# A change to a kernel

A Trainium2 kernel in raw Bass. Each change is traced through the code before it is run; then its result is given, and at the end why.

## The inputs

From the reference program:

~~~python
D_MODEL = 1024
BATCH = 1
SEQ = 1024
DEPTH = 1
DEC_BATCH = 1
DEC_SEQ = 1024
PAST_LEN = 128
GRID_W = 64
N_ATTN_HEADS = 8
ATTN_HEAD_DIM = 64
D_ATTN = N_ATTN_HEADS * ATTN_HEAD_DIM
WIN_ROWS_MAX = 8
WIN_COLS = 16
D_SSD = D_MODEL
SSD_HEAD_DIM = 64
N_SSD_HEADS = D_SSD // SSD_HEAD_DIM
SSD_GROUPS = 2
SSD_HEADS_PER_GROUP = N_SSD_HEADS // SSD_GROUPS
SSD_STATE = 128
SSD_CONV_W = 5
SSD_CHUNK = 128
D_XBC = D_SSD + 2 * SSD_GROUPS * SSD_STATE
DT_MIN = 1e-3
DT_MAX = 1e-1
D_MIX = D_ATTN + D_SSD
D_IN = 3 * D_ATTN + D_SSD + D_XBC + 2 * N_SSD_HEADS
D_FF = 2816
FFN_CONV_W = 3
EPS = 1e-6
kernel_name = 'hybrid_natten_ssd_encoder'
_drawn_inputs = setup_inputs
def setup_inputs(seed: int = 0) -> dict:
    key = jax.random.key(seed)
    ks = jax.random.split(key, 24)
    f32 = jnp.float32
    def nrm(k, shape, scale):
        return jax.random.normal(k, shape, f32) * scale
    def gain(k, shape):
        return 1.0 + 0.05 * jax.random.normal(k, shape, f32)
    dt0 = jnp.exp(jax.random.uniform(ks[12], (DEPTH, 2, N_SSD_HEADS), f32, math.log(DT_MIN), math.log(DT_MAX)))
    return {
        'x_prompt': nrm(ks[0], (BATCH, SEQ, D_MODEL), 1.0),
        'x_sample': nrm(ks[1], (DEC_BATCH, DEC_SEQ, D_MODEL), 1.0),
        'norm_mix_pre': gain(ks[2], (DEPTH, D_MODEL)),
        'norm_mix_post': gain(ks[3], (DEPTH, D_MODEL)),
        'w_in': nrm(ks[4], (DEPTH, D_MODEL, D_IN), D_MODEL ** -0.5),
        'attn_rpb': nrm(ks[5], (DEPTH, N_ATTN_HEADS, 2 * WIN_ROWS_MAX - 1, 2 * WIN_COLS - 1), 0.02),
        'attn_out_norm': gain(ks[6], (DEPTH, D_ATTN)),
        'ssd_conv_w': nrm(ks[7], (DEPTH, SSD_CONV_W, D_XBC), SSD_CONV_W ** -0.5),
        'ssd_conv_b': nrm(ks[8], (DEPTH, D_XBC), 0.02),
        'ssd_dt_bias': dt0 + jnp.log(-jnp.expm1(-dt0)),
        'ssd_a_log': jnp.log(jax.random.uniform(ks[9], (DEPTH, 2, N_SSD_HEADS), f32, 1.0, 16.0)),
        'ssd_d': gain(ks[10], (DEPTH, N_SSD_HEADS)),
        'ssd_norm': gain(ks[11], (DEPTH, D_SSD)),
        'w_out': nrm(ks[13], (DEPTH, D_MIX, D_MODEL), D_MIX ** -0.5),
        'norm_ffn_pre': gain(ks[14], (DEPTH, D_MODEL)),
        'norm_ffn_post': gain(ks[15], (DEPTH, D_MODEL)),
        'w_gate': nrm(ks[16], (DEPTH, D_MODEL, D_FF), D_MODEL ** -0.5),
        'w_up': nrm(ks[17], (DEPTH, D_MODEL, D_FF), D_MODEL ** -0.5),
        'ffn_conv_w': nrm(ks[18], (DEPTH, FFN_CONV_W, D_FF), FFN_CONV_W ** -0.5),
        'ffn_conv_b': nrm(ks[19], (DEPTH, D_FF), 0.02),
        'w_down': nrm(ks[20], (DEPTH, D_FF, D_MODEL), D_FF ** -0.5),
    }
def setup_inputs(seed=0):
    import zlib
    import numpy as np
    out = dict(_drawn_inputs(seed))
    spreads = {}
    factors = {'attn_rpb': 6.246, 'ssd_d': 3.333, 'ffn_conv_b': 5.063, 'ssd_conv_b': 3.192}
    for name, (base, spread) in spreads.items():
        noise = np.random.default_rng([zlib.crc32(name.encode()), seed]).standard_normal(out[name].shape)
        drawn = base * np.exp(spread * noise) if base else spread * noise
        out[name] = __import__('jax').numpy.asarray(drawn.astype(out[name].dtype))
    for name, factor in factors.items():
        out[name] = (out[name] * factor).astype(out[name].dtype)
    return out
~~~

## The kernel

This version passes the check below. Parts that the changes do not touch are left out, as marked.

~~~python
import concourse.bass as bass
from concourse import mybir
from contextlib import ExitStack
P = 128
SEQS = 2
T = 1024
D = 1024
KD = D // P
TT = T // P
HALF = 512
GRID_W, ROWS, KR, WIN_COLS = 64, 16, 8, 16
# ... lines 12 to 18 stand in the diff
FK = FF // P
EPS = 1e-6
MASKED = -1e30
# ... lines 22 to 32 left out
JOBS = [("in", 0, (0,)), ("in", 1, (0,)), ("in", 0, (1,)), ("in", 1, (1,))]
# ... lines 34 to 56 left out
UNIT_CHUNKS, UNITS_TO, RAW_OF, RAW_TO, RELEASE = [], [0], [], [0], []
# ... lines 58 to 68 left out
UNITS_W = len(UNIT_CHUNKS)
# ... lines 70 to 81 left out
H, H_LO, XBC, Q, K = 0, 8, 16, 28, 32
VK = 20
XTOK, SB, XW, ZT = 0, 8, 15, 16
B_T, C_T = XBC + 8, XBC + 10
BTOK, YBUF, SF = K, K + 2, K + 3
XT = 16
REGIONS = (8, 8, 12, 8)
# ... lines 89 to 99 left out
ZP = 8
def ahead(st):
    return UNITS_TO[j_in(X_BLOCK + 4)] + (st // 2 + 2 if st < 32 else st - 16 + 3)
PER = {"am_full": 8, "am_hi": 8, "am_lo": 8, "b_done": 7, "b_read": 7, "cb_done": TT, "cb_out": TT, "coef_exp": 2, "coef_in": 1,
# ... lines 104 to 108 left out
       "gelu_done": FK, "hi_done": NAPPLIED, "hi_split": UNITS_W, "hx_ready": TT, "in_copied": IN_BLOCKS, "ln_dt": 1, "lo_split": UNITS_W,
       "m_ready": 2 * TT, "mh_done": 2 * TT, "mix_read": TT, "mix_rt": TT, "mix_sq": TT, "mix_t": TT,
       "ml_done": 2 * TT, "norm_applied": NAPPLIED, "o2_copied": 2 * KD, "o_done": UNITS, "o_out": UNITS, "out_copied": 2 * KD,
# ... lines 112 to 123 stand in the diff
def encoder(nc, x, w_in, w_tok, w_out, w_gu, w_down, params, skip, rpb, gains, y):
    F = mybir.dt.float32
    ALU, ACT = mybir.AluOpType, mybir.ActivationFunctionType
    ctx = ExitStack()
    with ctx:
        def sb(name, shape):
            return ctx.enter_context(nc.sbuf_tensor(name, shape, F))
        def sem(name):
            return ctx.enter_context(nc.semaphore(name))
        R = mybir.dt.float32r
        def twin(name, width):
            at = -(-nc.sbuf_base // 32) * 32
# ... lines 136 to 140 left out
        class Arena:
            def __init__(self, tensors):
                self.views = [t[:, :].rearrange("p (k n) -> p k n", k=n) for t, n in zip(tensors, REGIONS)]
            def __getitem__(self, index):
# ... lines 145 to 147 left out
                base = sum(REGIONS[:i])
                assert hi <= base + REGIONS[i]
                return self.views[i][p, slice(lo - base, hi - base) if isinstance(k, slice) else k - base, n]
        arena, arena_r = Arena([f for f, _ in regions]), Arena([r for _, r in regions])
# ... lines 152 to 155 left out
        rows = sb("rows", [P, T])
        scal = sb("scal", [P, TT, 96])
        ident = sb("ident", [P, P])
# ... lines 159 to 166 left out
        skp = sb("skp", [P, SH])
# ... lines 168 to 172 left out
        nmx = sb("nmx", [P, 2])
        rsum = sb("rsum", [P, 2])
        rinv = sb("rinv", [P, 2])
        G = ctx.enter_context(nc.psum_tensor("G", [P, 4, HALF], F))
        A = ctx.enter_context(nc.psum_tensor("A", [P, 4, HALF], F))
        qb = sb("qb", [P, 2, P])
        def at(i):
            return i * T + 4 * min(max(i - 2, 0), 2)
        def t(i, n=T, o=0):
# ... lines 182 to 189 stand in the diff
            return arena_r[:, H + 4 * half + k // 2, (k % 2) * HALF:(k % 2 + 1) * HALF]
        def h_lo(k, half):
# ... lines 192 to 196 left out
        def att(k, half):
            return arena[:, Q + k, half * HALF:(half + 1) * HALF]
# ... lines 199 to 258 left out
        p0, p1, p2, p3 = G[:, 0:2, :], G[:, 2:4, :], A[:, 0:2, :], A[:, 2:4, :]
# ... lines 260 to 263 left out
        def cb(c, g):
            return rows[:, (c % 2) * 256 + g * P:(c % 2) * 256 + (g + 1) * P]
# ... lines 266 to 281 stand in the diff
        S = {n: sem(n) for n in names.split()}
        X1_LOADS = [2 + len(range(i, TT, 3)) for i in range(3)]
        w_in_sem = [S[f"w_in{i}"] for i in range(RAW_SLOTS)]
        CONSTS = 9
        block = ctx.enter_context(nc.Block())
        @block.sync
        def _(sp):
            sp.dma_start(prm[:, :], params).then_inc(S["params_in"], 16)
            sources = {"in": w_in, "tok": w_tok, "out": w_out, "outa": w_out, "outs": w_out, "gu": w_gu, "down": w_down}
            for s in range(SEQS):
                def nth(name, k):
                    return s * PER[name] + k
                def load(job):
                    kind, b, _ = JOBS[job]
                    for j, r in enumerate(range(RAW_TO[job], RAW_TO[job + 1])):
                        if kind == "seven":
# ... lines 298 to 315 left out
                sp.wait_ge(S["o_done"], nth("o_done", UNITS))
                sp.wait_ge(S["silu_done"], nth("silu_done", 12 + ZP))
                for i in range(2):
                    sp.dma_start(t_r(4 + i)[64:P], fixed_dram[:, 0:T]).then_inc(S["fixed_in"], 16)
                    sp.dma_start(t_r(6, HALF, i * HALF)[0:64], fixed_dram[:, T:T + HALF]).then_inc(S["fixed_in"], 16)
# ... lines 321 to 339 left out
        def _(pe):
            pe.wait_ge(S["const"], CONSTS)
            pe.wait_ge(S["params_in"], 16)
            for s in range(SEQS):
                def nth(name, k):
                    return s * PER[name] + k
# ... lines 346 to 428 left out
                for b in range(X_BLOCK, X_BLOCK + 4):
                    if b < X_BLOCK + 2:
                        pe.wait_ge(S["v_out"], nth("v_out", 6 + 2 * (b - X_BLOCK)))
# ... lines 432 to 434 left out
                    if b == X_BLOCK + 2:
# ... lines 436 to 438 left out
                        m.then_inc(S["scal_done"], 1)
                pe.wait_ge(S["scal_out"], nth("scal_out", 1))
                nc.tensor.matmul(A[:, 2, 0:TT * 32], last, scal[:, :, 32:64], start=True, stop=True)
                nc.tensor.matmul(A[:, 3, 0:TT * 32], first, scal[:, :, 64:96], start=True, stop=True).then_inc(S["tot_done"], 1)
# ... lines 443 to 449 left out
                def with_unit(st):
# ... lines 451 to 455 left out
                    elif st < UNITS:
                        m, k = divmod(st - 32, KD)
                        rows_unit(J_Z + m, k, in_g, z_free(m))
# ... lines 459 to 470 stand in the diff
                    if 1 <= st <= UNITS:
                        u = st - 1
                        pe.wait_ge(S["p_scaled"], nth("p_scaled", u + 1))
                        if u >= 1:
# ... lines 475 to 493 stand in the diff
                pe.wait_ge(S["pt_out"], nth("pt_out", UNITS))
                pe.wait_ge(S["silu_done"], nth("silu_done", 12))
                def turn_x(n):
                    c = TT - 1 - n
                    for part in range(3):
# ... lines 499 to 502 left out
                        for j in range(4 if part < 2 else 2):
                            m = nc.tensor.transpose(A[:, part, j * P:(j + 1) * P], arena[:, XBC + 4 * part + j, c * P:(c + 1) * P], ident[:, :])
# ... lines 505 to 512 left out
                def back_state(i):
                    pe.wait_ge(S["xw_ready"], nth("xw_ready", i + 1))
                    pe.wait_ge(S["xa_out"], nth("xa_out", 2 * i + 2))
                    if i < 2:
                        pe.wait_ge(S["z_copied"], nth("z_copied", ZP))
# ... lines 518 to 798 left out
        def _(act):
# ... lines 800 to 809 left out
            for s in range(SEQS):
                def nth(name, k):
                    return s * PER[name] + k
# ... lines 813 to 832 left out
                def turned_hi(n, gain, count):
                    half, k = divmod(n, KD)
                    act.wait_ge(S["xt_done"], nth("xt_done", count + n + 1))
                    first_part(n, h_hi(k, half), A[:, n % 4, :], col(gain, k))
                def turned_full(n):
                    half, k = divmod(n, KD)
                    act.wait_ge(S["norm_applied"], nth("norm_applied", N_FRONT + n + 1))
                    nc.scalar.mul(full(k, half), A[:, n % 4, :], col("ffn_pre", k)).then_inc(S["full_done"], 1)
# ... lines 841 to 857 left out
                act.wait_ge(S["weights_used"], nth("weights_used", 0))
# ... lines 859 to 870 left out
                def used(job):
                    split_to(uend(job) + 2)
# ... lines 873 to 879 stand in the diff
                    used(j_in(b))
                    if s and b in (2, 3):
                        tail_stats(s - 1, 2 * b)
                        tail_stats(s - 1, 2 * b + 1)
                    if b == DT_BLOCK:
                        act.wait_ge(S["y_saved"], nth("y_saved", 0))
                        nc.scalar.activation(x_, psum(b)[0:32], ACT.Identity, bias=prm[0:32, PC["dt_bias"]:PC["dt_bias"] + 1]).then_inc(S["in_copied"], 1)
                        act.wait_ge(S["exp_dt"], nth("exp_dt", 1))
                        nc.scalar.activation(u_, u_, ACT.Exp, scale=-1.0).then_inc(S["exp_dt_out"], 1)
# ... lines 889 to 894 stand in the diff
                nc.scalar.activation(u_, z_, ACT.Ln).then_inc(S["ln_dt"], 1)
                act.wait_ge(S["ln_dt"], nth("ln_dt", 1))
                nc.scalar.activation(z2, u_, ACT.Exp, scale=-1.0).then_inc(S["dt_back"], 1)
                split_to(UNITS_TO[J_V] + 8)
                act.wait_ge(S["cs_ready"], nth("cs_ready", 1))
                nc.scalar.copy(parts[0:32, :], x_).then_inc(S["cs_hi"], 1)
                split_to(UNITS_TO[J_V] + 10)
                act.wait_ge(S["q_rows"], nth("q_rows", 1))
                nc.scalar.copy(parts[64:96, :], q_).then_inc(S["q_hi"], 1)
                split_to(UNITS_TO[J_X] + 2)
                act.wait_ge(S["pads"], nth("pads", 1))
                def copy_x(j):
                    act.wait_ge(S["weights_used"], nth("weights_used", uend(j_in(X_BLOCK + j))))
                    if j >= 2:
                        act.wait_ge(S["conv_done"], nth("conv_done", j - 1))
                    nc.scalar.copy(t(2 + j % 2, T, 2), psum(X_BLOCK + j)).then_inc(S["in_copied"], 1)
                def tanh_half(i, src):
                    act.wait_ge(S["silu_done"], nth("silu_done", i))
                    nc.scalar.activation(t(4), src, ACT.Tanh).then_inc(S["tanh_done"], 1)
                def tanh_x(j):
                    act.wait_ge(S["conv_done"], nth("conv_done", j + 1))
# ... lines 916 to 925 stand in the diff
                    for p in ps:
# ... lines 927 to 929 left out
                        nc.scalar.mul(t(2 + p, T, 2), spans((p1, p0)[p]), 0.5).then_inc(S["z_copied"], 1)
# ... lines 931 to 935 left out
                act.wait_ge(S["scal_done"], nth("scal_done", 1))
# ... lines 937 to 942 left out
                for d in range(2):
                    nc.scalar.activation(scal[:, :, DTOT[d]:DTOT[d] + SH], scal[:, :, DTOT[d]:DTOT[d] + SH], ACT.Exp)
                    m = nc.scalar.activation(scal[:, :, ECS[d]:ECS[d] + SH], scal[:, :, ECS[d]:ECS[d] + SH], ACT.Exp)
                m.then_inc(S["coef_exp"], 1)
                act.wait_ge(S["coef_out"], nth("coef_out", 1))
                for d in range(2):
                    tot = A[:, 2 + d, 0:TT * 32].rearrange("p (c n) -> p c n", c=TT)[:, :, d * SH:(d + 1) * SH]
                    m = nc.scalar.activation(scal[:, :, DTOT[d]:DTOT[d] + SH], tot, ACT.Exp)
                m.then_inc(S["coef_exp"], 1)
                for st in range(UNITS + 1):
                    split_to(min(ahead(st), UNITS_TO[J_OUT]))
                    if st >= 40 and st % 8 == 0 and st < UNITS:
# ... lines 955 to 967 stand in the diff
                        copy_x(3 + st // 4)
                    if st % 4 == 0 and 4 <= st <= 36:
                        tanh_x(st // 4 + 2)
                    if st >= 40 and st % 8 in (1, 3):
                        q = 2 * ((st - 40) // 8) + st % 8 // 2
                        act.wait_ge(S["z_copied"], nth("z_copied", q + 1))
                        tanh_half(12 + q, t(2 + q % 2, T, 2))
                def square(k):
                    nc.scalar.activation(att_square(k), arena[:, Q + k, :], ACT.Square).then_inc(S["sq_done"], 1)
                for n in range(TT):
# ... lines 978 to 983 left out
                    nc.scalar.copy(arena[:, XTOK + c, 0:HALF], A[:, 0, :]).then_inc(S["xa_out"], 1)
                    act.wait_ge(S["xtok_done"], nth("xtok_done", 3 * n + 3))
                    nc.scalar.copy(arena[:, BTOK + c // 4, (c % 4) * 256:(c % 4 + 1) * 256], A[:, 2, 0:256]).then_inc(S["xa_out"], 1)
                    if n in (1, 2):
                        tanh_half(12 + 5 + n, t(1 + n, T, 2))
                    if n == 2:
                        act.wait_ge(S["o_out"], nth("o_out", UNITS))
# ... lines 991 to 993 left out
                def att_root():
                    act.wait_ge(S["sums_done"], nth("sums_done", 1))
                    nc.scalar.activation(srt[:, 0:8], A[:, 3, 0:8], ACT.Sqrt, bias=epsc[:, :], scale=1.0 / 512).then_inc(S["rt_done"], 1)
# ... lines 997 to 1000 left out
                def copy_cb(c):
# ... lines 1002 to 1004 left out
                    nc.scalar.copy(rows[:, (c % 2) * 256:(c % 2 + 1) * 256], A[:, 2 if c else 0, 0:256]).then_inc(S["cb_out"], 1)
# ... lines 1006 to 1025 left out
                def normed(c):
                    act.wait_ge(S["ri_done"], nth("ri_done", 2 + c // 4))
                    for g in range(GROUPS):
                        at = arena[:, ZT + c, g * HALF:(g + 1) * HALF]
# ... lines 1030 to 1220 left out
        def _(dve):
# ... lines 1222 to 1239 left out
            for s in range(SEQS):
                def nth(name, k):
                    return s * PER[name] + k
                tt, ts, stt = nc.vector.tensor_tensor, nc.vector.tensor_scalar, nc.vector.scalar_tensor_tensor
                rs = G[:, 2:4, :].rearrange("p a n -> p (a n)")
# ... lines 1245 to 1269 left out
                def tail_out(q, i):
                    dve.wait_ge(S["yo_rt"], q * PER["yo_rt"] + i + 1)
                    at = inverse(stat[:, 3, i:i + 1])
# ... lines 1273 to 1358 left out
                def rows_of_v(i):
                    src = G[:, (i + 2) % 4, :] if i >= 4 else A[:, i, :]
                    nc.vector.tensor_copy(arena[:, VK + i // 2, (i % 2) * HALF:(i % 2 + 1) * HALF], src).then_inc(S["v_out"], 1)
                dve.wait_ge(S["weights_used"], nth("weights_used", UNITS_TO[J_V + 1]))
# ... lines 1363 to 1367 left out
                tt(parts[96:P, :], q_, parts[64:96, :].bitcast(F), ALU.subtract).then_inc(S["parts_ready"], 1)
                split_to(UNITS_TO[J_X] + 2)
                dve.wait_ge(S["weights_used"], nth("weights_used", UNITS_TO[J_X]))
# ... lines 1371 to 1385 left out
                def silu(i, c):
                    dve.wait_ge(S["tanh_done"], nth("tanh_done", i + 1))
                    stt(c, t(4), 1.0, c, ALU.add, ALU.mult).then_inc(S["silu_done"], 1)
# ... lines 1389 to 1391 left out
                for j in range(3):
# ... lines 1393 to 1398 stand in the diff
                split_to(uend(j_in(X_BLOCK + 3)) + 2)
                silu_x(2)
                def coefs(at):
                    return scal[:, :, at:at + SH]
                dve.wait_ge(S["tot_done"], nth("tot_done", 1))
                for d in range(2):
                    m = tt(coefs(DTOT[d]), A[:, 2 + d, 0:TT * 32].rearrange("p (c n) -> p c n", c=TT)[:, :, d * SH:(d + 1) * SH],
                           coefs(ECS[d]), ALU.subtract)
                m.then_inc(S["coef_in"], 1)
                dve.wait_ge(S["coef_exp"], nth("coef_exp", 1))
# ... lines 1409 to 1428 stand in the diff
                    if 1 <= st <= 35 and st % 4:
                        conv(3 + st // 4, ((0, 1), (2, 3), (4,))[st % 4 - 1])
                    if st >= 40 and st % 8 in (2, 4):
                        q = 2 * ((st - 40) // 8) + st % 8 // 4
                        dve.wait_ge(S["z_copied"], nth("z_copied", q + 1))
                        silu(12 + q, t(2 + q % 2, T, 2))
                    if st < UNITS:
# ... lines 1436 to 1442 stand in the diff
                    dve.wait_ge(S["xtok_done"], nth("xtok_done", 3 * n + 2))
                    nc.vector.tensor_copy(arena[:, XTOK + TT - 1 - n, HALF:T], A[:, 1, :]).then_inc(S["xv_out"], 1)
                def back_sum(i):
                    c = TT - 1 - i
                    to, done = arena[:, SB + c - 1, :], spans((p0, p1)[i % 2])
                    if i:
                        dve.wait_ge(S["b_read"], nth("b_read", i))
                        after(tt(heads(to), heads(arena[:, SB + c, :]), per_head(DTOT[1], c), ALU.mult))
# ... lines 1451 to 1456 left out
                def masses(c, g):
# ... lines 1458 to 1467 left out
                    tt(t(2 * g + 1).rearrange("p (h n) -> p h n", h=GH), e.rearrange("p (h n) -> p h n", h=GH),
                       cb(c, g).unsqueeze(1).broadcast_to([P, GH, P]), ALU.mult).then_inc(S["m_ready"], 1)
                def from_behind(c):
                    dve.wait_ge(S["yib_done"], nth("yib_done", c + 1))
                    at = arena[:, SB + c, :]
                    tt(heads(at), heads(spans(p0)), per_head(ECS[1], c), ALU.mult).then_inc(S["yib_out"], 1)
                def from_ahead(c):
                    dve.wait_ge(S["yb_ready"], nth("yb_ready", c))
                    dve.wait_ge(S["yif_done"], nth("yif_done", c))
                    tt(heads(arena[:, SB + c - 1, :]), heads(spans(p3)), per_head(ECS[0], c), ALU.mult).then_inc(S["yif_out"], 1)
                def gated(c):
# ... lines 1479 to 1483 left out
                    tt(arena[:, ZT + c, :], y_, arena[:, ZT + c, :], ALU.mult).then_inc(S["u_ready"], 1)
# ... lines 1485 to 1546 left out
                def mix_out(i):
                    dve.wait_ge(S["mix_rt"], nth("mix_rt", i + 1))
                    at = inverse(stat[:, 1, i:i + 1])
# ... lines 1550 to 1560 left out
                def hx_out(i):
                    dve.wait_ge(S["x1_rt"], nth("x1_rt", i + 1))
                    at = inverse(stat[:, 2, i:i + 1])
# ... lines 1564 to 1685 left out
                for p in range(SEVEN, FK):
# ... lines 1687 to 1715 left out
                    tt(f_home(p)[:, HALF:T], banks[:, 2, :], part3, ALU.add).then_inc(S["evicted"], 1)
# ... lines 1717 to 1723 left out
                    dve.wait_ge(S["weights_used"], nth("weights_used", v + 6))
# ... lines 1725 to 1749 left out
        @block.gpsimd
        def _(pool):
            n = [0]
            def const(ins):
                n[0] += 1
                ins.then_inc(S["const"], 1)
                pool.wait_ge(S["const"], n[0])
            sel = nc.gpsimd.affine_select
            const(nc.gpsimd.memset(ones[:, :], 1.0))
            const(nc.gpsimd.memset(qb[:, :, :], 0.0))
            const(nc.gpsimd.memset(epsc[:, :], EPS))
            const(nc.gpsimd.memset(t(4), 0.0))
            const(nc.gpsimd.memset(ident[:, :], 0.0))
            const(sel(out=ident[:, :], in_=ident[:, :], compare_op=ALU.not_equal, fill=1.0, base=0, pattern=[[-1, P]], channel_multiplier=1))
# ... lines 1764 to 1769 stand in the diff
                pool.dma_start(less_dram[:, c:c + 2, :, :].rearrange("p c h n -> p (c h n)"), t(3)[0:64]).then_inc(S["fixed_saved"], 16)
# ... lines 1771 to 1781 stand in the diff
            pool.wait_ge(S["table_read"], 16 * HEADS)
            pool.dma_start(arena[:, K:K + PAIRS, 0:960], bias_dram.rearrange("a p n -> p a n")).then_inc(S["table_read"], 16)
            pool.wait_ge(S["table_read"], 16 * HEADS + 16)
            for h in range(HEADS):
                v = arena[(h % 2) * 64:(h % 2) * 64 + 64, K + h // 2, 0:960].rearrange("p (a n) -> p a n", a=15)
                sel(out=v[:, :, 0:48], in_=v[:, :, 0:48], compare_op=ALU.is_ge, fill=MASKED, base=WIN_COLS // 2,
                    pattern=[[0, 15], [1, 48]], channel_multiplier=-1).then_inc(S["table_masked"], 1)
                pool.wait_ge(S["table_masked"], 2 * h + 1)
# ... lines 1790 to 1797 stand in the diff
            def step():
                steps[0] += 1
                return steps[0]
            for s in range(SEQS):
                def nth(name, k):
                    return s * PER[name] + k
                def settled():
                    pool.sem_inc(S["settled"], 1)
# ... lines 1806 to 1823 left out
                settled()
                for a in range(8):
                    pool.dma_start(bass.AP(sums_dram.tensor, a * 8 * TT * T, [[TT * T + P, 8], [T, TT], [1, P]]),
                                   t_r(7)[a * 8:a * 8 + 8].rearrange("p (c n) -> p c n", c=TT)).then_inc(S["parts_saved"], 16)
                    pool.dma_start(bass.AP(less_dram.tensor, a * 8 * TT * HALF + a % 4 * P, [[TT * HALF, 8], [HALF, TT], [1, P]]),
# ... lines 1829 to 1836 stand in the diff
                    pool.wait_ge(S["silu_done"], nth("silu_done", 12 + q + 1))
                    settled()
# ... lines 1839 to 1872 stand in the diff
                def by_head(to, src, at, c, sem):
                    nc.gpsimd.tensor_tensor(heads(to), heads(src), per_head(at, c), ALU.mult).then_inc(S[sem], 1)
                def with_skip(c):
                    nc.gpsimd.tensor_tensor(heads(yb(c)), heads(arena[:, XTOK + c, :]), skp[:, :].unsqueeze(2).broadcast_to([P, SH, SP_]),
                                            ALU.mult).then_inc(S["pool_step"], 1)
                    pool.wait_ge(S["pool_step"], step())
                def add(c, at, sem):
                    nc.gpsimd.tensor_tensor(yb(c), yb(c), arena[:, SB + at, :], ALU.add).then_inc(S[sem], 1)
# ... lines 1881 to 1896 left out
                for c in range(TT):
# ... lines 1898 to 1903 left out
                    if c + 1 < TT:
                        if c:
                            pool.wait_ge(S["u_ready"], nth("u_ready", c))
# ... lines 1907 to 2008 left out
~~~

## The check

Each version is built for the chip and then run in the instruction-level simulator with its race detector on. The run must end, and the outputs must be finite and agree with the reference within bounds. A version can fail by a data race, a semaphore race, a deadlock, NaN or inf, wrong values, a read of memory that it has not written, or a refusal by the build. The simulator fills memory that was never written with NaN and refuses most reads of bytes that still belong to an earlier tile.

## Change 1, to the kernel above

~~~diff
--- before.py
+++ after.py
@@ -12,7 +12,13 @@
 HEADS, DH = 8, 64
 PAIRS = HEADS // 2
 UNITS = PAIRS * ROWS
-KEYS = KR * GRID_W
+QR, QC = 4, 16
+KEY_COLS = ((0, 24, 0), (8, 32, 1), (24, 32, 1), (40, 24, 2))
+KEY_ROWS = ((0, 8), (0, 11), (4, 11), (8, 8))
+TROWS = 12
+FORMS = ((0, 0, 24), (1, 8, 32), (3, 40, 24))
+TABLE_AT = (0, 2 * TROWS * 24, 2 * TROWS * (24 + 32))
+TABLE_WIDTH = 2 * TROWS * (24 + 32 + 24)
 SH, SP_, GROUPS = 16, 64, 2
 GH = SH // GROUPS
 FF = 2816
@@ -112,12 +118,19 @@
        "p_exp": UNITS, "p_scaled": UNITS, "pads": 2, "parts_ready": 1, "parts_saved": 256, "pt_done": UNITS, "pt_out": UNITS,
        "q_hi": 1, "q_ready": UNITS, "q_rows": 1, "r1_in0": 128, "r1_in1": 128, "ri_done": 3, "rows_ready": 1, "rs_done": 2, "rt_done": 3,
        "s_biased": UNITS, "s_done": UNITS, "scal_done": 1, "scal_out": 1, "sf_scaled": 6, "silu_done": 12 + ZP, "sq_done": 4,
-       "sums_done": 1,  "tanh_done": 12 + ZP, "tb_in": 16 * PAIRS, "tn_done": 2 * TT, "tot_done": 1, "u_ready": TT,
-       "un_done": TT, "usq_done": 2 * TT, "v_in": 32 * PAIRS, "v_out": TT, "v_saved": 16, "weights_used": UNITS_W,
+       "sums_done": 1,  "tanh_done": 12 + ZP, "tb_in0": 24 * PAIRS, "tb_in1": 24 * PAIRS, "tn_done": 2 * TT, "tot_done": 1, "u_ready": TT,
+       "un_done": TT, "usq_done": 2 * TT, "v_in0": 16 * PAIRS, "v_in1": 16 * PAIRS, "v_in2": 16 * PAIRS, "v_in3": 16 * PAIRS, "v_out": TT, "v_saved": 128, "weights_used": UNITS_W,
        "x1_ready": TT, "x1_rt": TT, "x1_saved": 16 * TT, "x1_sq": TT, "x_rt": 2, "x_scaled": TT, "x_sq": TT, "xa_out": 2 * TT,
        "xt_done": N_FRONT + N_FFN, "xtok_done": 3 * TT, "xv_out": TT, "xw_ready": 14, "y_saved": 16 * TT, "yb_ready": TT,
        "yd_done": 2 * TT, "yib_done": 7, "yib_out": 7, "yif_done": 7, "yif_out": 7, "yo_read": TT, "yo_ready": TT, "yo_rt": TT,
        "yo_sq": TT, "yo_t": TT, "z_back0": 16, "z_back1": 16, "z_copied": ZP, "z_saved0": 64, "z_saved1": 64}
+def unit_of(st):
+    pair_, block = divmod(st, 16)
+    return pair_, block // 4, block % 4
+def table_of(st):
+    pair_, cb, _ = unit_of(st)
+    return 3 * pair_ + KEY_COLS[cb][2]
+TABLE_ENDS = [max(st for st in range(UNITS) if table_of(st) == n) for n in range(3 * PAIRS)]
 def down_ahead(half, k):
     j = J_DOWN + half * KD
     return UNITS_TO[j - 1] + k // UC + 4 if half else UNITS_TO[j] + max(2, k // UC + 1)
@@ -182,8 +195,21 @@
             return tmp[:, at(i) + o:at(i) + o + n]
         pbuf = t(0).rearrange("p (a n) -> p a n", a=2)
         ptbuf = t(1).rearrange("p (a n) -> p a n", a=2)
-        v_even = t(6).rearrange("p (a n) -> p a n", a=8)
-        v_odd = t(7, 7 * P).rearrange("p (a n) -> p a n", a=7)
+        def v_tiles(cb):
+            return t(6 + cb // 2, HALF, (cb % 2) * HALF).rearrange("p (a n) -> p a n", a=4)
+        def in_grid(ap):
+            return ap.rearrange("p (r c) -> p r c", c=GRID_W)
+        def block_of(ap, st):
+            _, cb, rb = unit_of(st)
+            return in_grid(ap)[:, rb * QR:(rb + 1) * QR, cb * QC:(cb + 1) * QC]
+        def key_count(st):
+            _, cb, rb = unit_of(st)
+            return KEY_ROWS[rb][1] * KEY_COLS[cb][1]
+        def bias_of(st):
+            _, cb, rb = unit_of(st)
+            nc_ = KEY_COLS[cb][1]
+            o = (4, TROWS, TROWS, 0)[rb] * nc_
+            return table(table_of(st))[:, o:o + key_count(st)]
         def t_r(i, n=T, o=0):
             return tmp_r[:, at(i) + o:at(i) + o + n].bitcast(F)
         def h_hi(k, half):
@@ -266,16 +292,19 @@
         def sq_junk():
             return rows[:, HALF:T]
         gain_mix, gain_ffn, unused = t(4), t(0), t(7)
-        table = t(5, 960)
+        def table(n):
+            return rows if n % 2 else t(5)
         z_dram = nc.dram_tensor("gate_by_token", (T, D), F, kind="Internal").ap()
         x1_dram = nc.dram_tensor("x1_by_token", (T, D), F, kind="Internal").ap()
-        v_dram = nc.dram_tensor("v_by_token", (T, PAIRS * P), F, kind="Internal").ap()
+        v_dram = [nc.dram_tensor(f"v_by_token{i}", (ROWS * n, PAIRS * P), F, kind="Internal").ap() for i, (_, n, _) in enumerate(KEY_COLS)]
+        tables_dram = nc.dram_tensor("tables_by_block", (PAIRS, P, TABLE_WIDTH), F, kind="Internal").ap()
         sums_dram = nc.dram_tensor("sums_by_head", (64, TT, GH, P), F, kind="Internal").ap()
         less_dram = nc.dram_tensor("less_by_group", (64, TT, 4, P), F, kind="Internal").ap()
         fixed_dram = nc.dram_tensor("heads_of_rows", (64, T + HALF), F, kind="Internal").ap()
         pad_dram = nc.dram_tensor("padded_bias", (HEADS * 15, 127), F, kind="Internal").ap()
         f_dram = nc.dram_tensor("f_by_chunk", (F_KEPT, P, T), F, kind="Internal").ap()
         bias_dram = nc.dram_tensor("bias_tables", (PAIRS, P, 960), F, kind="Internal").ap()
+        blocks_dram = [nc.dram_tensor(f"bias_by_block{i}", (HEADS, QC, 15 * n), F, kind="Internal").ap() for i, (_, _, n) in enumerate(FORMS)]
         names = " ".join(PER) + """ params_in w_in0 w_in1 w_in2 w_in3 settled const dve_step pool_step scratch rpb_pad table_read
             table_masked table_saved fixed_made fixed_saved x_in0 x_in1 x_in2 x_in3 x_in4 x_in5 x_in6
             x_in7 x_res3 x1_in0 x1_in1 x1_in2"""
@@ -459,12 +488,13 @@
                 for st in range(UNITS + 2):
                     late = st >= 32 and (st - 32) % KD == 0
                     if st < UNITS:
-                        rs = min(max(st % ROWS - KR // 2, 0), ROWS - KR)
+                        pair_, cb, rb = unit_of(st)
+                        c0, nk, _ = KEY_COLS[cb]
+                        r0, nr = KEY_ROWS[rb]
                         pe.wait_ge(S["q_ready"], nth("q_ready", st + 1))
                         if st >= 2:
                             pe.wait_ge(S["s_biased"], nth("s_biased", st - 1))
-                        nc.tensor.matmul(A[:, st % 2, :], qb[:, st % 2, :],
-                                         arena[:, K + st // ROWS, rs * GRID_W:rs * GRID_W + KEYS],
+                        nc.tensor.matmul(A[:, st % 2, 0:nr * nk], qb[:, st % 2, :], in_grid(arena[:, K + pair_, :])[:, r0:r0 + nr, c0:c0 + nk],
                                          start=True, stop=True).then_inc(S["s_done"], 1)
                         if not late:
                             with_unit(st)
@@ -475,19 +505,24 @@
                             pe.wait_ge(S["pt_out"], nth("pt_out", u))
                         else:
                             pe.wait_ge(S["coef_exp"], nth("coef_exp", 2))
-                        for j in range(4):
-                            m = nc.tensor.transpose(A[:, 2, j * P:(j + 1) * P], pbuf[:, u % 2, j * P:(j + 1) * P], ident[:, :])
+                        _, cb, rb = unit_of(u)
+                        w = 4 * KEY_COLS[cb][1]
+                        for j in range(-(-KEY_ROWS[rb][1] // 4)):
+                            m = nc.tensor.transpose(A[0:w, 2, j * P:(j + 1) * P], pbuf[:, u % 2, j * w:(j + 1) * w], ident[:, :])
                         m.then_inc(S["pt_done"], 1)
                     if st >= 2:
                         u = st - 2
-                        rs = min(max(u % ROWS - KR // 2, 0), ROWS - KR)
+                        pair_, cb, rb = unit_of(u)
+                        r0, nr = KEY_ROWS[rb]
+                        chunks = -(-nr // 4)
                         pe.wait_ge(S["pt_out"], nth("pt_out", u + 1))
-                        pe.wait_ge(S["v_in"], nth("v_in", 32 * (u // ROWS + 1)))
+                        pe.wait_ge(S[f"v_in{cb}"], nth(f"v_in{cb}", 16 * (pair_ + 1)))
                         if u >= 1:
                             pe.wait_ge(S["o_out"], nth("o_out", u))
-                        for j in range(4):
-                            vv = (v_even if rs % 2 == 0 else v_odd)[:, rs // 2 + j, :]
-                            m = nc.tensor.matmul(A[:, 3, 0:P], vv, ptbuf[:, u % 2, j * P:(j + 1) * P], start=(j == 0), stop=(j == 3))
+                        for j in range(chunks):
+                            keys = min(4, nr - 4 * j) * KEY_COLS[cb][1]
+                            m = nc.tensor.matmul(A[:, 3, 0:P], v_tiles(cb)[0:keys, r0 // 4 + j, :], ptbuf[0:keys, u % 2, j * P:(j + 1) * P],
+                                                 start=(j == 0), stop=(j == chunks - 1))
                         m.then_inc(S["o_done"], 1)
                     if late:
                         with_unit(st)
@@ -873,7 +908,6 @@
                     act.wait_ge(S["weights_used"], nth("weights_used", uend(job)))
                 def psum(b):
                     return G[:, 2 * (b % 2):2 * (b % 2) + 2, :].rearrange("p a n -> p (a n)")
-                act.wait_ge(S["table_saved"], 16)
                 x_, u_, z_, z2 = (t(i)[0:32] for i in (0, 1, 5, 6))
                 q_, parts = t(5)[64:96], tmp_r[:, at(7):at(8)]
                 for b in range(X_BLOCK):
@@ -889,6 +923,7 @@
                     elif b < DT_BLOCK:
                         nc.scalar.mul(arena[:, Q + b, :], psum(b), DH ** -0.5).then_inc(S["in_copied"], 1)
                     else:
+                        act.wait_ge(S["table_saved"], 16 * 24)
                         nc.scalar.copy(arena[:, K + b - DT_BLOCK - 1, :], psum(b)).then_inc(S["in_copied"], 1)
                 split_to(UNITS_TO[J_V] + 6)
                 act.wait_ge(S["dt_floor"], nth("dt_floor", 1))
@@ -916,10 +951,9 @@
                     tanh_half(j, arena[:, XBC + j, :])
                 def rows_out(u):
                     act.wait_ge(S["o_done"], nth("o_done", u + 1))
-                    r = u % ROWS
                     for hh in range(2):
-                        o = nc.scalar.copy(arena[hh * 64:(hh + 1) * 64, Q + u // ROWS, r * 64:(r + 1) * 64],
-                                           A[hh * 64:(hh + 1) * 64, 3, hh * 64:(hh + 1) * 64])
+                        o = nc.scalar.copy(block_of(arena[hh * 64:(hh + 1) * 64, Q + unit_of(u)[0], :], u),
+                                           A[hh * 64:(hh + 1) * 64, 3, hh * 64:(hh + 1) * 64].rearrange("p (r c) -> p r c", c=QC))
                     o.then_inc(S["o_out"], 1)
                 def copy_z(m, ps=range(2)):
                     act.wait_ge(S["weights_used"], nth("weights_used", uend(J_Z + m)))
@@ -955,13 +989,16 @@
                         copy_z((st - 40) // 8)
                     if st < UNITS:
                         act.wait_ge(S["s_biased"], nth("s_biased", st + 1))
-                        nc.scalar.activation(pbuf[:, st % 2, :], pbuf[:, st % 2, :], ACT.Exp, bias=nmx[:, st % 2:st % 2 + 1],
+                        p_ = pbuf[:, st % 2, 0:key_count(st)]
+                        nc.scalar.activation(p_, p_, ACT.Exp, bias=nmx[:, st % 2:st % 2 + 1],
                                              accum_out=rsum[:, st % 2:st % 2 + 1]).then_inc(S["p_exp"], 1)
                     if 1 <= st <= UNITS:
                         u = st - 1
                         act.wait_ge(S["pt_done"], nth("pt_done", u + 1))
                         act.wait_ge(S["o_done"], nth("o_done", max(0, u - 1)))
-                        nc.scalar.copy(ptbuf[:, u % 2, :], A[:, 2, :]).then_inc(S["pt_out"], 1)
+                        _, cb, rb = unit_of(u)
+                        w, n = 4 * KEY_COLS[cb][1], -(-KEY_ROWS[rb][1] // 4) * P
+                        nc.scalar.copy(ptbuf[0:w, u % 2, 0:n], A[0:w, 2, 0:n]).then_inc(S["pt_out"], 1)
                     if 2 <= st:
                         rows_out(st - 2)
                     if st % 4 == 0 and st <= 32:
@@ -1393,6 +1430,7 @@
                     split_to(uend(j_in(X_BLOCK + j)) + 2)
                     if j == 0:
                         dve.wait_ge(S["v_out"], nth("v_out", TT))
+                        dve.wait_ge(S["table_saved"], 16 * 30)
                     conv(j, range(5))
                     if j:
                         silu_x(j - 1)
@@ -1409,20 +1447,20 @@
                 for d in range(2):
                     m = tt(coefs(WST[d]), coefs(DTOT[d]), coefs(WST[d]), ALU.mult)
                 m.then_inc(S["coef_out"], 1)
-                dve.wait_ge(S["v_saved"], nth("v_saved", 16))
+                dve.wait_ge(S["v_saved"], nth("v_saved", 128))
                 for st in range(UNITS):
                     split_to(min(ahead(st), UNITS_TO[J_OUT]))
                     if st < UNITS:
                         dve.wait_ge(S["s_done"], nth("s_done", st + 1))
-                        dve.wait_ge(S["tb_in"], nth("tb_in", 16 * (st // ROWS + 1)))
+                        n = table_of(st)
+                        dve.wait_ge(S[f"tb_in{n % 2}"], nth(f"tb_in{n % 2}", 16 * (n // 2 + 1)))
                         dve.wait_ge(S["pt_done"], nth("pt_done", max(0, st - 1)))
                         if st < 2:
                             dve.wait_ge(S["parts_ready"], nth("parts_ready", 1))
                         dve.sem_inc(S["settled"], 1)
-                        rs0 = min(max(st % ROWS - KR // 2, 0), ROWS - KR)
-                        ro = rs0 - st % ROWS + KR - 1
+                        nk = key_count(st)
                         nc.vector.tensor_tensor_reduce(
-                            out=pbuf[:, st % 2, :], in0=A[:, st % 2, :], in1=table[:, ro * 64:ro * 64 + KEYS], scale=1.0,
+                            out=pbuf[:, st % 2, 0:nk], in0=A[:, st % 2, 0:nk], in1=bias_of(st), scale=1.0,
                             scalar=-3e38, op0=ALU.add, op1=ALU.max, accum_out=mx[:, st % 2:st % 2 + 1]).then_inc(S["dve_step"], 1)
                         dve.wait_ge(S["dve_step"], step())
                         ts(nmx[:, st % 2:st % 2 + 1], mx[:, st % 2:st % 2 + 1], -1.0, None, ALU.mult).then_inc(S["s_biased"], 1)
@@ -1436,7 +1474,8 @@
                         dve.wait_ge(S["p_exp"], nth("p_exp", st + 1))
                         nc.vector.reciprocal(rinv[:, st % 2:st % 2 + 1], rsum[:, st % 2:st % 2 + 1]).then_inc(S["dve_step"], 1)
                         dve.wait_ge(S["dve_step"], step())
-                        ts(pbuf[:, st % 2, :], pbuf[:, st % 2, :], rinv[:, st % 2:st % 2 + 1], None, ALU.mult).then_inc(S["p_scaled"], 1)
+                        p_ = pbuf[:, st % 2, 0:key_count(st)]
+                        ts(p_, p_, rinv[:, st % 2:st % 2 + 1], None, ALU.mult).then_inc(S["p_scaled"], 1)
                     if st % 4 == 0 and 4 <= st <= 36:
                         silu_x(st // 4 + 2)
                 def rows_of_x(n):
@@ -1764,6 +1803,11 @@
             const(sel(out=t(0, P), in_=t(4, P), compare_op=ALU.is_ge, fill=MASKED, base=0, pattern=[[1, P]], channel_multiplier=-1))
             const(sel(out=t(0, P, P), in_=t(4, P), compare_op=ALU.is_ge, fill=MASKED, base=0, pattern=[[-1, P]], channel_multiplier=1))
             const(nc.gpsimd.memset(t(3), 0.0))
+            pool.dma_start(pad_dram, t(4, 127)[0:HEADS * 15]).then_inc(S["rpb_pad"], 16)
+            pool.dma_start(skp[:, :], bass.AP(skip.tensor, 0, [[0, P], [1, SH]])).then_inc(S["rpb_pad"], 16)
+            pool.wait_ge(S["rpb_pad"], 32)
+            pool.dma_start(pad_dram[:, 48:79], rpb).then_inc(S["rpb_pad"], 16)
+            pool.wait_ge(S["rpb_pad"], 48)
             for c in range(TT):
                 pool.dma_start(sums_dram[:, c, :, :].rearrange("p h n -> p (h n)"), t(3)[0:64]).then_inc(S["fixed_saved"], 16)
             for c in range(0, TT, 2):
@@ -1771,11 +1815,6 @@
             pool.wait_ge(S["fixed_made"], 1)
             pool.dma_start(fixed_dram[:, 0:T], t(1)[0:64]).then_inc(S["fixed_saved"], 16)
             pool.dma_start(fixed_dram[:, T:T + HALF], t(2, HALF)[0:64]).then_inc(S["fixed_saved"], 16)
-            pool.dma_start(pad_dram, t(4, 127)[0:HEADS * 15]).then_inc(S["rpb_pad"], 16)
-            pool.dma_start(skp[:, :], bass.AP(skip.tensor, 0, [[0, P], [1, SH]])).then_inc(S["rpb_pad"], 16)
-            pool.wait_ge(S["rpb_pad"], 32)
-            pool.dma_start(pad_dram[:, 48:79], rpb).then_inc(S["rpb_pad"], 16)
-            pool.wait_ge(S["rpb_pad"], 48)
             for h in range(HEADS):
                 pool.dma_start(bass.AP(bias_dram.tensor, h * 64 * 960, [[64, 15], [960, 64], [1, 64]]),
                                bass.AP(pad_dram.tensor, h * 15 * 127 + 63, [[127, 15], [-1, 64], [1, 64]])).then_inc(S["table_read"], 16)
@@ -1790,8 +1829,42 @@
                 sel(out=v[:, :, 16:64], in_=v[:, :, 16:64], compare_op=ALU.is_ge, fill=MASKED, base=WIN_COLS // 2 - 1 - 16,
                     pattern=[[0, 15], [-1, 48]], channel_multiplier=1).then_inc(S["table_masked"], 1)
                 pool.wait_ge(S["table_masked"], 2 * h + 2)
-            pool.dma_start(bias_dram.rearrange("a p n -> p a n"), arena[:, K:K + PAIRS, 0:960]).then_inc(S["table_saved"], 16)
-            pool.wait_ge(S["table_saved"], 16)
+            for form, (cb, c0, nk) in enumerate(FORMS):
+                for h in range(HEADS):
+                    at_ = (h % 2) * 64 + cb * QC
+                    pool.dma_start(blocks_dram[form][h].rearrange("p (a n) -> p a n", a=15),
+                                   arena[at_:at_ + QC, K + h // 2, 0:960].rearrange("p (a n) -> p a n", a=15)[:, :, c0:c0 + nk]
+                                   ).then_inc(S["table_saved"], 16)
+            pool.wait_ge(S["table_saved"], 16 * 24)
+            def table_part(form, masked):
+                cols = TROWS * FORMS[form][2]
+                at = TABLE_AT[form] + masked * cols
+                return tables_dram[:, :, at:at + cols].rearrange("a p n -> p a n")
+            def staged(form):
+                return arena[:, XT:XT + PAIRS, TABLE_AT[form] // 2:TABLE_AT[form] // 2 + TROWS * FORMS[form][2]]
+            pool.wait_ge(S["xt_done"], KD)
+            for form, (cb, c0, nk) in enumerate(FORMS):
+                for hh in range(2):
+                    for rl in range(QR):
+                        p0_ = hh * 64 + rl * QC
+                        pool.dma_start(staged(form)[p0_:p0_ + QC],
+                                       bass.AP(blocks_dram[form].tensor, hh * QC * 15 * nk + (3 - rl) * nk,
+                                               [[15 * nk, QC], [2 * QC * 15 * nk, PAIRS], [1, TROWS * nk]])).then_inc(S["table_read"], 16)
+            pool.wait_ge(S["table_read"], 16 * (HEADS + 25))
+            for form in range(3):
+                pool.dma_start(table_part(form, 0), staged(form)).then_inc(S["table_saved"], 16)
+            pool.wait_ge(S["table_saved"], 16 * 27)
+            for form in range(3):
+                for h in range(HEADS):
+                    v = staged(form)[(h % 2) * 64:(h % 2) * 64 + 64, h // 2, :].rearrange("p (a n) -> p a n", a=TROWS)
+                    sel(out=v[:, 0:3, :], in_=v[:, 0:3, :], compare_op=ALU.is_ge, fill=MASKED, base=QC - 1,
+                        pattern=[[QC, 3], [0, FORMS[form][2]]], channel_multiplier=-1).then_inc(S["table_masked"], 1)
+                    sel(out=v[:, 8:11, :], in_=v[:, 8:11, :], compare_op=ALU.is_ge, fill=MASKED, base=-QC,
+                        pattern=[[-QC, 3], [0, FORMS[form][2]]], channel_multiplier=1).then_inc(S["table_masked"], 1)
+            pool.wait_ge(S["table_masked"], 8 * HEADS)
+            for form in range(3):
+                pool.dma_start(table_part(form, 1), staged(form)).then_inc(S["table_saved"], 16)
+            pool.wait_ge(S["table_saved"], 16 * 30)
             assert n[0] == CONSTS
             pool.wait_ge(S["fixed_saved"], 16 * 14)
             steps = [0]
@@ -1829,8 +1902,11 @@
                                    t_r(7)[64 + a * 8:64 + a * 8 + 8].rearrange("p (c n) -> p c n", c=TT)).then_inc(S["parts_saved"], 16)
                 pool.wait_ge(S["v_out"], nth("v_out", TT))
                 settled()
-                pool.dma_start(v_dram.rearrange("(i p) n -> p i n", p=P),
-                               arena[:, VK:VK + 4, :].rearrange("p a (b n) -> p (a b) n", b=2)).then_inc(S["v_saved"], 16)
+                for cb, (c0, nk, _) in enumerate(KEY_COLS):
+                    for r in range(2):
+                        pool.dma_start(bass.AP(v_dram[cb].tensor, r * nk * HALF, [[HALF, nk], [2 * nk * HALF, TT], [1, HALF]]),
+                                       arena[r * GRID_W + c0:r * GRID_W + c0 + nk, VK:VK + 4, :].rearrange("p a (b n) -> p (a b) n", b=2)
+                                       ).then_inc(S["v_saved"], 16)
                 def save_z(q):
                     m, pair_ = divmod(q, 2)
                     i, half = divmod(m, 2)
@@ -1839,34 +1915,40 @@
                     r0 = half * HALF + pair_ * 256
                     pool.dma_start(z_dram[r0:r0 + 256, i * HALF:(i + 1) * HALF].rearrange("(a p) n -> p a n", p=P),
                                    t(2 + pair_, T, 2).rearrange("p (a n) -> p a n", a=2)).then_inc(S[f"z_saved{pair_}"], 16)
-                def load_v(hp):
-                    cols = slice(hp * P, (hp + 1) * P)
+                def load_v(hp, cb):
+                    rows_ = 4 * KEY_COLS[cb][1]
                     settled()
-                    pool.dma_start(v_even, v_dram[:, cols].rearrange("(i p) n -> p i n", p=P)).then_inc(S["v_in"], 16)
+                    pool.dma_start(v_tiles(cb)[0:rows_], v_dram[cb][:, hp * P:(hp + 1) * P].rearrange("(a p) n -> p a n", p=rows_)
+                                   ).then_inc(S[f"v_in{cb}"], 16)
+                def load_table(n):
+                    hp, form = divmod(n, 3)
+                    cols = 2 * TROWS * FORMS[form][2]
                     settled()
-                    pool.dma_start(v_odd, v_dram[64:64 + 7 * P, cols].rearrange("(i p) n -> p i n", p=P)).then_inc(S["v_in"], 16)
-                def load_table(hp):
-                    settled()
-                    pool.dma_start(table, bias_dram[hp]).then_inc(S["tb_in"], 16)
-                pool.wait_ge(S["v_saved"], nth("v_saved", 16))
+                    pool.dma_start(table(n)[:, 0:cols], tables_dram[hp][:, TABLE_AT[form]:TABLE_AT[form] + cols]).then_inc(S[f"tb_in{n % 2}"], 16)
+                pool.wait_ge(S["v_saved"], nth("v_saved", 128))
                 pool.wait_ge(S["parts_saved"], nth("parts_saved", 256))
-                load_v(0)
+                load_v(0, 0)
                 load_table(0)
+                pool.wait_ge(S["scal_done"], nth("scal_done", 1))
+                load_table(1)
+                for cb in range(1, 4):
+                    load_v(0, cb)
                 for st in range(UNITS):
-                    hp, r = divmod(st, ROWS)
-                    if hp and r == 1:
-                        pool.wait_ge(S["s_biased"], nth("s_biased", st - 1))
-                        load_table(hp)
-                    if hp and r == 2:
-                        pool.wait_ge(S["o_done"], nth("o_done", st - 2))
-                        load_v(hp)
+                    for n in range(3 * PAIRS - 2):
+                        if st == TABLE_ENDS[n] + 2:
+                            pool.wait_ge(S["s_biased"], nth("s_biased", TABLE_ENDS[n] + 1))
+                            load_table(n + 2)
+                    if st >= 7 and st % 4 == 3 and (st - 7) // 4 < 12:
+                        hp, cb = divmod((st - 7) // 4, 4)
+                        pool.wait_ge(S["o_done"], nth("o_done", st - 3))
+                        load_v(hp + 1, cb)
                     pool.wait_ge(S["s_done"], nth("s_done", max(0, st - 1)))
                     if st == 0:
                         pool.wait_ge(S["pads"], nth("pads", 1))
                     settled()
                     for hh in range(2):
-                        m = nc.gpsimd.tensor_copy(qb[hh * 64:(hh + 1) * 64, st % 2, hh * 64:(hh + 1) * 64],
-                                                  arena[hh * 64:(hh + 1) * 64, Q + hp, r * 64:(r + 1) * 64])
+                        m = nc.gpsimd.tensor_copy(qb[hh * 64:(hh + 1) * 64, st % 2, hh * 64:(hh + 1) * 64].rearrange("p (r c) -> p r c", c=QC),
+                                                  block_of(arena[hh * 64:(hh + 1) * 64, Q + unit_of(st)[0], :], st))
                     m.then_inc(S["q_ready"], 1)
                     if st > 40 and st % 8 in (5, 7):
                         save_z(2 * ((st - 40) // 8) + st % 8 // 2 - 2)
~~~

### Trace

1. Hunks, in order.
   - Constants: query blocks of 4 rows by 16 columns, `KEY_COLS`, `KEY_ROWS`, `FORMS`, table offsets.
   - `PER`: `tb_in0/1`, `v_in0..3`, `v_saved` 128; `unit_of`, `table_of`, `TABLE_ENDS`.
   - Views: `v_tiles` in t(6) and t(7), `block_of`, `bias_of`, and `table(n)` in `rows` or t(5); new DRAM tensors.
   - PE: score matmul, transposes and PV matmul at block sizes.
   - ACT: `table_saved` wait moved to the K copies; `rows_out` reshaped by `block_of`; Exp and `ptbuf` copy narrowed.
   - DVE: a `table_saved` 480 wait before `conv`; reduce and scale narrowed.
   - Pool: pad DMAs moved up, table building through arena XT, V saves, V and table loads, and the `qb` copy.

2. Geometry. Rows 4..7 have window starts 0..3 and need keys 0..10, which is `(0, 11)`. Rows 8..11 need 4..14, and rows 12..15 need 8..15. The column mask keeps q-8..q+7, clamped at the edges. Block 0 needs 0..22, block 1 needs 8..38, block 2 needs 24..54 and block 3 needs 40..63. All fit.

3. Bias index. Staging starts at source row 3-rl, so staged row t holds a = t+3-rl. The wanted a is kr-4rb-rl+7, so t = kr-4rb+4. For rb 0 that starts at 4; rb 1 (key 0), rb 2 (key 4) and rb 3 (key 8) all start at 0. `(4, TROWS, TROWS, 0)` agrees. The first sel keeps p <= 16t+15, i.e. t >= rl; the second keeps p >= 16+16t', i.e. t <= rl+7. Both are right.

4. Do the table semaphores count correctly? Saves: 24, then 27, then 30 DMAs. `table_read`: 8+1+24 = 33 = HEADS+25. `table_masked`: 16 + 48 = 64 = `8 * HEADS`. Pool waits before issuing each later save group, so ACT's 384 cannot be met by later increments. The two unwaited sels touch rows 0:3 and 8:11, which are disjoint.

5. Is the staging area free? It is arena 16..19, columns 0..959. Pool waits `xt_done` 8, the first half's transposes. V rows go to 20..23. The later `conv` into XBC is behind `table_saved` 480. K is overwritten only behind `table_saved` 384. These close.

6. Does removing ACT's early wait expose t(0) or t(1)? The old `table_saved` 16 counted none of the `fixed_saved` DMAs from t(1) itself. It did imply `fixed_made`. The fixed producer and its neighbouring waits are left out, so no finding follows.

7. V. A save writes row 2i+r at `(2i+r)*nk`, from partitions 64r+c0; eight DMAs give 128. A load takes 4*nk partitions, 96 or 128. For rb 1 the tiles are 0,1,2, for rb 2 they are 1,2,3, and for rb 3 they are 2,3. At st 7 Pool waits `o_done` 4, so pair 0 block 0 is finished; at st 51 it waits 48 and loads (3,3). Each `v_in` receives four loads, 64.

8. Tables. Ends are 3, 11, 15, 19, 27, 31, 35, 43, 47, 51, 59, 63. At st 5 Pool waits `s_biased` 4, then loads n=2 over n=0; its first use is st 12. The last load, n=11, follows the end of n=9 (51), and first use is st 60. Six loads per parity give 96. Width is at most 768 of 1024. `load_table(1)` over `rows` waits `scal_done`, and later `copy_cb` on ACT follows all `s_biased` waits. No cycle: Pool at st 7 needs unit 3's output, whose queries were already supplied.

9. Operands. Scores use at most 352 columns, within one bank. Transposes write partitions 0..95 or 0..127. PV contracts 72, 88, 96 or 128 partitions from start 0. Step 9's list needs correcting: with nk 24 the last chunk has 3*24 = 72 partitions, and with nk 32 it has 3*32 = 96, so 88 never occurs. Starts are legal.

10. Do the transposes read only written probabilities? DVE writes `pbuf[:, st % 2, 0:nk]` with nk = `key_count(st)`, and Exp and scale use the same width. PE reads `pbuf[:, u % 2, j * w:(j + 1) * w]` for `range(-(-KEY_ROWS[rb][1] // 4))`.
    - u=0: 8*24 = 192 written, two chunks of 96, 192 read.
    - u=1: 11*24 = 264 written, three chunks of 96, 288 read. Columns 264..287 of slot 1, which are t(0) columns 776..799, come from no attention write.
    - u=2: columns 264..287 of slot 0, written by nothing in u=0.
    - u=5: 11*32 = 352 written, 384 read.

11. Who wrote those bytes earlier? The printed writers of t(0) are the two sels, `t(0, P)` and `t(0, P, P)`, which cover columns 0..255, and `x_`, which is t(0)[0:32]. On partitions 32..127 columns 264..287 and 776..799 have no printed writer in the first sequence. The old code wrote and read all 512 columns of each slot, so its passing proves nothing about earlier contents. Front-end scratch lines are left out and could cover them.

12. Does the padding reach the output? The transpose puts extra columns into PSUM partitions 72..95 of chunk 2. ACT copies `A[0:w, 2, 0:n]`, but PV uses `ptbuf[0:keys]` with keys 72. Values would therefore be right, yet the read itself is of unwritten memory, which the check refuses.

13. Weighing. Geometry, masks, counts and reuse orders close. The one open fault is the 12-row transpose over 11 written rows, met at unit 1 of the first sequence on every schedule unless an omitted line had filled t(0). The forecast is a read of never-written memory, with real uncertainty from the omitted front end.

Verdict before the run: it reads memory that it has not written, or goes out of bounds (chance of passing: 42 in 100).

### Result

The version produced NaN or inf.

~~~text
NonfiniteError: A has 2304 nan elements, 6.25%
~~~

## Trying a fix

Steps 10 to 12 found it. The copy reads `A[0:96, 2, 0:384]`, 36,864 elements at unit 1; 24 padding keys times queries 32..127 give 2304, or 6.25%. Repair both transpose and `ptbuf` copy: narrowing only one leaves stale PSUM or unwritten `pbuf` being read.

~~~diff
--- before.py
+++ after.py
@@ -509,5 +509,6 @@
                         w = 4 * KEY_COLS[cb][1]
                         for j in range(-(-KEY_ROWS[rb][1] // 4)):
-                            m = nc.tensor.transpose(A[0:w, 2, j * P:(j + 1) * P], pbuf[:, u % 2, j * w:(j + 1) * w], ident[:, :])
+                            keys = min(4, KEY_ROWS[rb][1] - 4 * j) * KEY_COLS[cb][1]
+                            m = nc.tensor.transpose(A[0:keys, 2, j * P:(j + 1) * P], pbuf[:, u % 2, j * w:j * w + keys], ident[:, :])
                         m.then_inc(S["pt_done"], 1)
                     if st >= 2:
@@ -998,6 +999,10 @@
                         act.wait_ge(S["o_done"], nth("o_done", max(0, u - 1)))
                         _, cb, rb = unit_of(u)
-                        w, n = 4 * KEY_COLS[cb][1], -(-KEY_ROWS[rb][1] // 4) * P
-                        nc.scalar.copy(ptbuf[0:w, u % 2, 0:n], A[0:w, 2, 0:n]).then_inc(S["pt_out"], 1)
+                        nr_ = KEY_ROWS[rb][1]
+                        for lo_, hi_ in ((0, nr_ // 4), (nr_ // 4, -(-nr_ // 4))):
+                            if lo_ < hi_:
+                                keys = min(4, nr_ - 4 * lo_) * KEY_COLS[cb][1]
+                                o = nc.scalar.copy(ptbuf[0:keys, u % 2, lo_ * P:hi_ * P], A[0:keys, 2, lo_ * P:hi_ * P])
+                        o.then_inc(S["pt_out"], 1)
                     if 2 <= st:
                         rows_out(st - 2)
~~~

The last chunk of an 11-row unit now moves 72 or 96 keys, exactly what DVE wrote and what the PV matmul reads; 8-row units have two full chunks. `pt_out` still rises once per unit, on the last copy, as in `rows_out`. The new risk is that earlier copy resting on ACT order. Later units, the second sequence and omitted waits on `rows` or t(1) may still hide a race. Chance of passing: 77 in 100.

The patched version passed the check.

The run confirms that the narrowed transposes and `ptbuf` copies keep unwritten columns out of A and that the checked orders and values hold (it was not run on a chip). The patch cures the fault, since the padding is no longer read at all, and adds no wait. It gives up the single evacuation: each of the 32 11-row units now takes two ACT copies. The two hunks were tested together, so neither is proven alone.

## Why change 1 failed

The deciding rule is the check's: memory that was never written holds NaN. A transpose carries each input column to its own output partition, as `in.T @ identity` on the Trainium skill's TensorE page implies. Before the change the reduce wrote all 512 columns of a slot and the four transposes read the same 512. On a chip the padding would not harm these outputs, because PV reads only `ptbuf[0:keys]` (not run).

The trace in hindsight. The cause was right, but the predicted form was not: the message is a NonfiniteError on A, not a refused read. Steps 10 and 11 decided it. Step 12 is false in "which the check refuses": the NaN fill was read and transposed, and it was reported only in A. Step 13 repeats this in "a read of never-written memory" as the outcome. Step 9's first list is also false in its 88, as the step itself corrects; nothing rests on it. Step 11 left open that "Front-end scratch lines are left out and could cover them". The count settles that doubt: nothing had made those bytes finite on 96 partitions, and the other 32 fit the rows of `x_`. The recounts of 33 table reads, 64 masks and 30 saves hold, and the patched version passed with them unchanged.

To carry over. When a kernel moves to blocks of varying size, compare each rounded-up chunk read with the columns written so far, for every use of every buffer slot: a wider block can reach columns that earlier uses of the slot never wrote, as unit 5 does past column 352. Here padding that the last matmul discards still had to be finite for the checker, or not be read by the `ptbuf` copy.
